# Slot choice for the hidden activations of the last expert in the mixture-of-experts tail

A Trainium2 kernel in Tile, reviewed for correctness before it was run.

## The reference

~~~python
import math
import jax, jax.numpy as jnp
from jax import lax
import numpy as np
D_MODEL = 1024
BATCH = 1
SEQ = 512
DEPTH = 1
D_RNN = 1024
RNN_BLOCKS = 4
RNN_BW = D_RNN // RNN_BLOCKS
CONV_W = 4
LRU_C = 8.0
ATT_GROUPS = ((128, 1), (512, 4), (2048, 16))
N_GROUPS = len(ATT_GROUPS)
ATT_HEADS = 8
ATT_HEAD_DIM = 64
ATT_W = ATT_HEADS * ATT_HEAD_DIM
ATT_BLOCK = 128
OFF_XR = 0
OFF_YR = OFF_XR + D_RNN
OFF_Q = OFF_YR + D_RNN
OFF_K = OFF_Q + N_GROUPS * ATT_W
OFF_V = OFF_K + N_GROUPS * ATT_W
OFF_GA = OFF_V + N_GROUPS * ATT_W
OFF_GB = OFF_GA + D_MODEL
N_IN = OFF_GB + D_MODEL
N_EXPERTS = 32
TOP_K = 4
D_FF = D_MODEL
SWIGLU_ALPHA = 1.702
SWIGLU_LIMIT = 7.0
MOE_BLOCK = 128
PLE_DIM = 256
ALPHA = (2.0 * DEPTH) ** 0.25
BETA = (8.0 * DEPTH) ** -0.25
LN_EPS = 1e-5
kernel_name = 'hybrid_rglru_dilated_attn_moe_deepnorm'
def _layer_norm(x, g, b):
    xf = x.astype(jnp.float32)
    mu = jnp.mean(xf, axis=-1, keepdims=True)
    var = jnp.mean(jnp.square(xf - mu), axis=-1, keepdims=True)
    y = (xf - mu) * lax.rsqrt(var + LN_EPS)
    return (y * g.astype(jnp.float32) + b.astype(jnp.float32)).astype(x.dtype)
def _causal_conv(x, w, b):
    C = x.shape[-1]
    y = lax.conv_general_dilated(x, w[:, None, :].astype(x.dtype), window_strides=(1,),
                                 padding=((CONV_W - 1, 0),),
                                 dimension_numbers=('NWC', 'WIO', 'NWC'),
                                 feature_group_count=C)
    return y + b.astype(x.dtype)
def _rg_lru(xc, w_rg, b_rg, w_ig, b_ig, lam):
    B, S, C = xc.shape
    xf = xc.astype(jnp.float32)
    xb = xf.reshape(B, S, RNN_BLOCKS, RNN_BW)
    r = jax.nn.sigmoid(jnp.einsum('bsnc,ncd->bsnd', xb, w_rg.astype(jnp.float32)).reshape(B, S, C) + b_rg)
    i = jax.nn.sigmoid(jnp.einsum('bsnc,ncd->bsnd', xb, w_ig.astype(jnp.float32)).reshape(B, S, C) + b_ig)
    log_a = -LRU_C * r * jax.nn.softplus(-lam.astype(jnp.float32))
    a = jnp.exp(log_a)
    bx = jnp.sqrt(-jnp.expm1(2.0 * log_a)) * (i * xf)
    def combine(left, right):
        a1, b1 = left
        a2, b2 = right
        return a1 * a2, a2 * b1 + b2
    _, h = lax.associative_scan(combine, (a, bx), axis=1)
    return h.astype(xc.dtype)
def _dilated_window_attention(q, k, v, dilation, n_back):
    B, S, H, Dh = q.shape
    L = S // dilation
    nb = -(-L // ATT_BLOCK)
    Lp = nb * ATT_BLOCK
    def split(t):
        t = t.reshape(B, L, dilation, H, Dh).transpose(0, 2, 1, 3, 4).reshape(B * dilation, L, H, Dh)
        t = jnp.pad(t, ((0, 0), (0, Lp - L), (0, 0), (0, 0)))
        return t.reshape(B * dilation, nb, ATT_BLOCK, H, Dh)
    def with_prev(t):
        prev = jnp.pad(t[:, :-1], ((0, 0), (1, 0), (0, 0), (0, 0), (0, 0)))
        return jnp.concatenate([prev, t], axis=2)
    qb = split(q)
    kw = with_prev(split(k))
    vw = with_prev(split(v))
    s = jnp.einsum('bnqhd,bnkhd->bnhqk', qb, kw,
                   preferred_element_type=jnp.float32) * (Dh ** -0.5)
    qi = jnp.arange(ATT_BLOCK)[:, None]
    kj = jnp.arange(2 * ATT_BLOCK)[None, :]
    diff = ATT_BLOCK + qi - kj
    kpos = (jnp.arange(nb) * ATT_BLOCK - ATT_BLOCK)[:, None, None] + kj[None]
    valid = (diff >= 0)[None] & (diff <= n_back)[None] & (kpos >= 0)
    s = jnp.where(valid[None, :, None], s, -jnp.inf)
    lse = jax.nn.logsumexp(s, axis=-1)
    pr = jnp.exp(s - lse[..., None])
    o = jnp.einsum('bnhqk,bnkhd->bnqhd', pr.astype(vw.dtype), vw)
    o = o.reshape(B * dilation, Lp, H, Dh)[:, :L]
    o = o.reshape(B, dilation, L, H, Dh).transpose(0, 2, 1, 3, 4).reshape(B, S, H, Dh)
    lse = lse.transpose(0, 1, 3, 2).reshape(B * dilation, Lp, H)[:, :L]
    lse = lse.reshape(B, dilation, L, H).transpose(0, 2, 1, 3).reshape(B, S, H)
    return o, lse
def _mixer(u, w_in, conv_w, conv_b, w_rg, b_rg, w_ig, b_ig, lru_lambda, w_rnn_out, w_att_out, w_out):
    B, S, _ = u.shape
    z = u @ w_in
    xr, yr, q_all, k_all, v_all, ga, gb = jnp.split(
        z, [OFF_YR, OFF_Q, OFF_K, OFF_V, OFF_GA, OFF_GB], axis=-1)
    h = _rg_lru(_causal_conv(xr, conv_w, conv_b), w_rg, b_rg, w_ig, b_ig, lru_lambda)
    y_a = (jax.nn.gelu(yr) * h) @ w_rnn_out
    outs, lses = [], []
    for gi, (window, dil) in enumerate(ATT_GROUPS):
        sl = slice(gi * ATT_W, (gi + 1) * ATT_W)
        shp = (B, S, ATT_HEADS, ATT_HEAD_DIM)
        o, lse = _dilated_window_attention(q_all[..., sl].reshape(shp), k_all[..., sl].reshape(shp),
                                           v_all[..., sl].reshape(shp), dil, window // dil)
        outs.append(o)
        lses.append(lse)
    wts = jax.nn.softmax(jnp.stack(lses), axis=0)
    o = jnp.einsum('gbsh,gbshd->bshd', wts.astype(u.dtype), jnp.stack(outs))
    y_b = o.reshape(B, S, ATT_W) @ w_att_out
    merged = jax.nn.sigmoid(ga) * y_a + jax.nn.sigmoid(gb) * y_b
    return merged @ w_out
def _moe(x, w_router, b_router, w_gate, b_gate, w_up, b_up, w_down, b_down):
    B, S, D = x.shape
    T = B * S
    xt = x.reshape(T, D)
    logits = (xt @ w_router).astype(jnp.float32) + b_router.astype(jnp.float32)
    top_v, top_e = lax.top_k(logits, TOP_K)
    gates = jax.nn.softmax(top_v, axis=-1)
    flat_e = top_e.reshape(-1)
    flat_g = gates.reshape(-1)
    A = T * TOP_K
    order = jnp.argsort(flat_e)
    e_sorted = flat_e[order]
    counts = jnp.bincount(flat_e, length=N_EXPERTS)
    padded = (counts + MOE_BLOCK - 1) // MOE_BLOCK * MOE_BLOCK
    pend = jnp.cumsum(padded)
    pstart = pend - padded
    cstart = jnp.cumsum(counts) - counts
    dest = pstart[e_sorted] + (jnp.arange(A) - cstart[e_sorted])
    n_blk = -(-A // MOE_BLOCK) + N_EXPERTS
    P = n_blk * MOE_BLOCK
    buf_tok = jnp.zeros((P,), jnp.int32).at[dest].set((order // TOP_K).astype(jnp.int32))
    buf_w = jnp.zeros((P,), jnp.float32).at[dest].set(flat_g[order])
    blk_expert = jnp.minimum(jnp.searchsorted(pend, jnp.arange(n_blk) * MOE_BLOCK, side='right'),
                             N_EXPERTS - 1)
    xb = xt[buf_tok].reshape(n_blk, MOE_BLOCK, D)
    def expert_block(args):
        xe, e = args
        g = xe @ w_gate[e] + b_gate[e]
        up = xe @ w_up[e] + b_up[e]
        g = jnp.minimum(g, SWIGLU_LIMIT)
        up = jnp.clip(up, -SWIGLU_LIMIT, SWIGLU_LIMIT)
        hdn = (up + 1.0) * (g * jax.nn.sigmoid(SWIGLU_ALPHA * g))
        return hdn @ w_down[e] + b_down[e]
    yb = lax.map(expert_block, (xb, blk_expert)).reshape(P, D)
    y = jnp.zeros((T, D), jnp.float32).at[buf_tok].add(yb.astype(jnp.float32) * buf_w[:, None])
    return y.astype(x.dtype).reshape(B, S, D)
def setup_inputs(seed: int = 0) -> dict:
    key = jax.random.key(seed)
    ks = jax.random.split(key, 32)
    L = DEPTH
    nrm = lambda k, shape, scale: jax.random.normal(k, shape, jnp.float32) * scale
    col_scale = jnp.ones((N_IN,), jnp.float32).at[OFF_V:OFF_GA].set(BETA)
    u = jax.random.uniform(ks[10], (L, D_RNN), jnp.float32, 0.9, 0.999)
    s = u ** (1.0 / LRU_C)
    lru_lambda = jnp.log(s) - jnp.log1p(-s)
    return {
        'x': nrm(ks[0], (BATCH, SEQ, D_MODEL), 1.0),
        'p': nrm(ks[1], (DEPTH, BATCH, SEQ, PLE_DIM), 1.0),
        'w_in': nrm(ks[2], (L, D_MODEL, N_IN), D_MODEL ** -0.5) * col_scale,
        'conv_w': nrm(ks[3], (L, CONV_W, D_RNN), CONV_W ** -0.5),
        'conv_b': nrm(ks[4], (L, D_RNN), 0.01),
        'w_rg': nrm(ks[5], (L, RNN_BLOCKS, RNN_BW, RNN_BW), RNN_BW ** -0.5),
        'b_rg': nrm(ks[6], (L, D_RNN), 0.01),
        'w_ig': nrm(ks[7], (L, RNN_BLOCKS, RNN_BW, RNN_BW), RNN_BW ** -0.5),
        'b_ig': nrm(ks[8], (L, D_RNN), 0.01),
        'lru_lambda': lru_lambda,
        'w_rnn_out': nrm(ks[11], (L, D_RNN, D_MODEL), D_RNN ** -0.5),
        'w_att_out': nrm(ks[12], (L, ATT_W, D_MODEL), ATT_W ** -0.5),
        'w_out': nrm(ks[13], (L, D_MODEL, D_MODEL), BETA * D_MODEL ** -0.5),
        'ln1_g': 1.0 + nrm(ks[14], (L, D_MODEL), 0.02),
        'ln1_b': nrm(ks[15], (L, D_MODEL), 0.02),
        'w_router': nrm(ks[16], (L, D_MODEL, N_EXPERTS), D_MODEL ** -0.5),
        'b_router': nrm(ks[17], (L, N_EXPERTS), 0.01),
        'w_gate': nrm(ks[18], (L, N_EXPERTS, D_MODEL, D_FF), BETA * D_MODEL ** -0.5),
        'b_gate': nrm(ks[19], (L, N_EXPERTS, D_FF), 0.01),
        'w_up': nrm(ks[20], (L, N_EXPERTS, D_MODEL, D_FF), BETA * D_MODEL ** -0.5),
        'b_up': nrm(ks[21], (L, N_EXPERTS, D_FF), 0.01),
        'w_down': nrm(ks[22], (L, N_EXPERTS, D_FF, D_MODEL), BETA * D_FF ** -0.5),
        'b_down': nrm(ks[23], (L, N_EXPERTS, D_MODEL), 0.01),
        'ln2_g': 1.0 + nrm(ks[24], (L, D_MODEL), 0.02),
        'ln2_b': nrm(ks[25], (L, D_MODEL), 0.02),
        'w_ple': nrm(ks[26], (L, PLE_DIM, D_MODEL), BETA * PLE_DIM ** -0.5),
        'w_ple_gate': nrm(ks[27], (L, D_MODEL, D_MODEL), D_MODEL ** -0.5),
        'b_ple_gate': nrm(ks[28], (L, D_MODEL), 0.01),
        'ln3_g': 1.0 + nrm(ks[29], (L, D_MODEL), 0.02),
        'ln3_b': nrm(ks[30], (L, D_MODEL), 0.02),
    }
def reference(x, p, w_in, conv_w, conv_b, w_rg, b_rg, w_ig, b_ig, lru_lambda, w_rnn_out,
              w_att_out, w_out, ln1_g, ln1_b, w_router, b_router, w_gate, b_gate, w_up, b_up,
              w_down, b_down, ln2_g, ln2_b, w_ple, w_ple_gate, b_ple_gate, ln3_g, ln3_b):
    for i in range(DEPTH):
        h = _mixer(x, w_in[i], conv_w[i], conv_b[i], w_rg[i], b_rg[i], w_ig[i], b_ig[i],
                   lru_lambda[i], w_rnn_out[i], w_att_out[i], w_out[i])
        x = _layer_norm(ALPHA * x + h, ln1_g[i], ln1_b[i])
        h = _moe(x, w_router[i], b_router[i], w_gate[i], b_gate[i], w_up[i], b_up[i],
                 w_down[i], b_down[i])
        x = _layer_norm(ALPHA * x + h, ln2_g[i], ln2_b[i])
        ple = (p[i] @ w_ple[i]) * jax.nn.sigmoid(x @ w_ple_gate[i] + b_ple_gate[i])
        x = _layer_norm(ALPHA * x + ple, ln3_g[i], ln3_b[i])
    return x
_first_inputs = setup_inputs
def setup_inputs(seed=0):
    import zlib
    import numpy as np
    out = dict(_first_inputs(seed))
    spreads = {}
    factors = {'conv_b': 5.434,
     'b_rg': 64.0,
     'b_ig': 64.0,
     'b_router': 20.13,
     'b_gate': 29.774,
     'b_up': 58.675,
     'b_down': 8.0,
     'ln2_g': 8.414,
     'ln2_b': 8.269,
     'b_ple_gate': 64.0,
     'ln3_g': 8.591,
     'ln3_b': 8.116}
    for name, (base, spread) in spreads.items():
        noise = np.random.default_rng([zlib.crc32(name.encode()), seed]).standard_normal(out[name].shape)
        drawn = base * np.exp(spread * noise) if base else spread * noise
        out[name] = __import__('jax').numpy.asarray(drawn.astype(out[name].dtype))
    for name, factor in factors.items():
        out[name] = (out[name] * factor).astype(out[name].dtype)
    return out
_narrow_inputs = setup_inputs
def setup_inputs(seed=0):
    out = dict(_narrow_inputs(seed))
    wider = {'b_rg': 3.32, 'ln2_g': 3.21, 'ln2_b': 3.21, 'b_ple_gate': 12.0, 'ln3_g': 3.3, 'ln3_b': 3.3}
    for name, times in wider.items():
        mean = out[name].mean()
        out[name] = (mean + times * (out[name] - mean)).astype(out[name].dtype)
    return out
_drawn_inputs = setup_inputs
def setup_inputs(seed=0):
    import zlib
    import numpy as np
    out = dict(_drawn_inputs(seed))
    spreads = {}
    factors = {}
    for name, (base, spread) in spreads.items():
        noise = np.random.default_rng([zlib.crc32(name.encode()), seed]).standard_normal(out[name].shape)
        drawn = base * np.exp(spread * noise) if base else spread * noise
        out[name] = __import__('jax').numpy.asarray(drawn.astype(out[name].dtype))
    for name, factor in factors.items():
        out[name] = (out[name] * factor).astype(out[name].dtype)
    return out
~~~

## The kernel before

This version deadlocked:

~~~text
DeadlockException: Deadlock detected!
Tile hh_15024 (needed by I-15028, InstActivation from kernel.py::38) is waiting for a slot of tag 'hh' (without tag= or offset=, a tile's tag is its name) of pool 'mw' (bufs=1); all of that tag's slots are held by hh_15006.
Tile wraw_14966 (needed by I-14967, InstDMACopy from kernel.py::1056) is waiting for a slot of tag 'wraw' (without tag= or offset=, a tile's tag is its name) of pool 'w' (bufs=2); all of that tag's slots are held by wraw_14962, wraw_14964.
If the tiles on a line above must be live at the same time, raise bufs= for their tag or give some of them another tag.
  line 1215, in kernel: with tile.TileContext(nc) as tc:
~~~

Parts that the change does not touch are left out, as marked.

~~~python
import math
from collections import deque
from contextlib import ExitStack
import concourse.bass as bass
import concourse.tile as tile
from concourse import mybir
from concourse.masks import make_identity
F32 = mybir.dt.float32
F32R = mybir.dt.float32r
BF16 = mybir.dt.bfloat16
I32 = mybir.dt.int32
U32 = mybir.dt.uint32
AF = mybir.ActivationFunctionType
OP = mybir.AluOpType
AX = mybir.AxisListType
PSUM = bass.MemoryType.PSUM
S = 512
D = 1024
KT = D // 128
R = 4
HEADS = 8
NG = 3
AW = 512
OFF_XR, OFF_YR, OFF_Q, OFF_K, OFF_V, OFF_GA, OFF_GB = 0, 1024, 2048, 3584, 5120, 6656, 7680
E = 32
TOP = 4
PLE = 256
SM = 64
ALPHA = 2.0 ** 0.25
EPS = 1e-5
NEG = -1e30
# ... lines 32 to 45 left out
def build(tc, a, out):
    nc = tc.nc
    V, A, T = [InOrder(tc, engine) for engine in (nc.vector, nc.scalar, nc.tensor)]
    G = nc.gpsimd
    w_in = a["w_in"][0]
    def hi_lo(hi, lo, src):
        A.activation(hi, src, AF.Copy)
        V.tensor_tensor(lo, src, hi.bitcast(F32), op=OP.subtract)
    def mm3(ps, lhs, rhs, first, last):
        T.matmul(ps, lhs[0], rhs[0], start=first, stop=False)
# ... lines 56 to 62 left out
    const = top.enter_context(tc.tile_pool(name="const", bufs=1))
    ident = const.tile([128, 128], F32, name="ident")
    make_identity(nc, ident)
    dram = top.enter_context(tc.tile_pool(name="dram", bufs=1, space=bass.MemoryType.DRAM))
    tab = dram.tile([S, D], F32, name="tab")
    gtab = dram.tile([S, E], F32, name="gtab")
    yall = dram.tile([E * 128, D], F32, name="yall")
    pled = dram.tile([S, D], F32, name="pled")
    phase1 = stack()
    wp = phase1.enter_context(tc.tile_pool(name="w", bufs=2))
    def w_load(parts, kt=KT):
        n = sum(p.shape[1] for p in parts)
        raw = wp.tile([128, kt, n], F32, name="wraw", bufs=2)
# ... lines 76 to 81 left out
    def w_split(raw, into=None):
        _, kt, n = raw.shape
        if into is None:
            into = [wp.tile([128, kt, n], F32R, name=name) for name in ("whi", "wlo")]
# ... lines 86 to 98 left out
    bgu = const.tile([128, D], F32R, name="bgu")
    bdn = const.tile([128, D], F32R, name="bdn")
    xt_st = stack()
    xtp = xt_st.enter_context(tc.tile_pool(name="xt", bufs=1))
    xth = xtp.tile([128, KT, S], F32R, name="xth")
    xtl = xtp.tile([128, KT, S], F32R, name="xtl")
# ... lines 105 to 111 left out
    op_ = o_st.enter_context(tc.tile_pool(name="o", bufs=1))
    def o_tile(p, dt=F32):
        return op_.tile([128, S], dt, name=f"o{p}", tag=f"o{p}")
    def gh_tile(n, dt=F32):
        return op_.tile([128, 2, S], dt, name=f"gh{n}", tag=f"gh{n}")
    ot = [o_tile(p) for p in range(4)]
    att = stack()
    ap_ = att.enter_context(tc.tile_pool(name="att", bufs=2))
    mk = att.enter_context(tc.tile_pool(name="mask", bufs=1))
    dr = att.enter_context(tc.tile_pool(name="attd", bufs=2, space=bass.MemoryType.DRAM))
    ps_p = att.enter_context(tc.tile_pool(name="psp", bufs=2, space=PSUM))
    ps_s = att.enter_context(tc.tile_pool(name="pss", bufs=2, space=PSUM))
    ps_t = att.enter_context(tc.tile_pool(name="pst", bufs=2, space=PSUM))
    ps_o = att.enter_context(tc.tile_pool(name="pso", bufs=1, space=PSUM))
    mask0 = mk.tile([128, 256], F32, name="mask0")
    mask12 = mk.tile([128, 2, 128], F32, name="mask12")
    with tc.tile_pool(name="mtmp", bufs=1) as mt:
        di = mt.tile([128, 256], I32, name="di")
        G.iota(di, pattern=[[-1, 256]], base=128, channel_multiplier=1)
        df = mt.tile([128, 256], F32, name="df")
        V.tensor_copy(df, di)
        d4 = mt.tile([128, 128], I32, name="d4")
        V.tensor_scalar(d4, di[:, 128:], 3, None, op0=OP.bitwise_and)
        d4f = mt.tile([128, 128], F32, name="d4f")
        V.tensor_copy(d4f, d4)
        t0 = mt.tile([128, 256], F32, name="t0")
# ... lines 138 to 147 left out
    def qkv_items(p, st):
# ... lines 149 to 155 left out
        def qk_item(n, ps=None):
            if n == 0:
                st["q"] = ap_.tile([128, NG, S], F32, name="q")
                st["k"] = ap_.tile([128, NG, 2, S], F32, name="k")
# ... lines 160 to 163 left out
            if ps is None:
                if n % 2 == 0:
                    st["w"] = w_unit([cols(off, g) for off, g, _ in todo[n:n + 2]])
                ps = ps_p.tile([128, S], F32, name="pp")
                project(ps, st["w"], n % (st["w"][0].shape[2] // 128))
            todo[n][2](todo[n][1], ps)
        def v_item(n, first):
            key = "v0" if first else "v12"
            if n == 0:
                st["w"] = w_unit([cols(OFF_V, 0, 256)] if first else [cols(OFF_V, 1), cols(OFF_V, 2)])
                st[key] = ap_.tile([128, R, 256], F32, name=key)
            ps = ps_p.tile([128, 2, 256], F32, name="pp")
# ... lines 176 to 185 left out
    def gate_items():
        w = []
        def item(c):
            if c % 2 == 0:
                w.append(w_unit([w_in[:, OFF_YR + c * 128:OFF_YR + c * 128 + 256]]))
            ps = ps_p.tile([128, S], F32, name="pp")
# ... lines 192 to 194 left out
    def att_a(p, n, st):
        if n == 0:
            st["st"] = ap_.tile([128, 2, R, 4], F32, name="st")
            st["u"] = ap_.tile([128, 2, R, 2, 64], F32, name="u")
# ... lines 199 to 201 left out
        s0 = ps_s.tile([128, 2, 256], F32, name="s")
# ... lines 203 to 205 left out
        s12 = ps_s.tile([128, 2, 256], F32, name="s")
# ... lines 207 to 209 left out
        nm = ap_.tile([128, 2, 2], F32, name="nm")
        for side, (s, mask, c) in enumerate(((s0, mask0, lo), (s12, mask12.rearrange("p a b -> p (a b)"), 0))):
            m = ap_.tile([128, 2, 256], F32, name=f"sm{side}")
# ... lines 213 to 220 left out
        if n == R - 1:
            t = st["other"] = ap_.tile([128, 2, R, 4], F32, name="other")
            d = [dr.tile([S, 4], F32, name=f"d{side}") for side in range(2)]
# ... lines 224 to 229 left out
    def att_b(n, sm):
        pts = []
        for side in range(2):
            bs = range(2) if n or side else (1,)
            tp = ps_t.tile([128, 2, 2, 128], F32, name="pt")
            for h in range(2):
                for b in bs:
                    T.transpose(tp[:, h, b], sm[side][:, h, b * 128:b * 128 + 128], ident)
            pt = ap_.tile([128, 2, 2, 128], F32, name=f"pt{side}")
# ... lines 239 to 245 left out
    def att_c(p, n, st, pts):
        o = ps_o.tile([128, 2, 2, 64], F32, name="o")
        v0 = sts[p - p % 2]["v0"]
        for h in range(2):
            c = p % 2 * 128 + h * 64
            for b in range(2) if n else (1,):
                T.matmul(o[:, 0, h], pts[0][:, h, b], v0[:, n - 1 + b, c:c + 64], start=b == 0 or n == 0, stop=b == 1)
        for h in range(2):
            for g in range(2):
# ... lines 255 to 257 left out
    def att_d(p, st):
        own, other = st["st"], st["other"]
        top_ = ap_.tile([128, 2, R, 2], F32, name="top")
        V.tensor_tensor(top_, own[..., 0:2], other[..., 0:2], op=OP.max)
        e = ap_.tile([128, 2, 2, R, 2], F32, name="e")
        z = ap_.tile([128, 2, R, 2], F32, name="z")
# ... lines 264 to 273 left out
        oT = ps_o.tile([128, S], F32, name="oT")
# ... lines 275 to 290 left out
    for q in range(4):
        for kk in range(2):
            k = 2 * q + kk
            tp = ps_t.tile([128, S], F32, name="pt")
# ... lines 295 to 297 left out
        if q == 0:
            w = w_split(raw[0])
            ps = ps_p.tile([128, S], F32, name="pp")
# ... lines 301 to 330 left out
    mgp = mg_st.enter_context(tc.tile_pool(name="mg", bufs=1, side="right"))
    def mg_tile(j, c, dt=F32):
        return mgp.tile([128, S], dt, name=f"mg{j}_{c}", tag=f"mg{j}_{c}")
# ... lines 334 to 336 left out
    fp = mid.enter_context(tc.tile_pool(name="mid", bufs=2))
    oth = fp.tile([128, 4, S], F32R, name="oth", bufs=1)
    ghh = fp.tile([128, KT, S], F32R, name="ghh", bufs=1)
    otl, ghl = [], []
    mid_ps = stack()
    ps_p = mid_ps.enter_context(tc.tile_pool(name="psp", bufs=4, space=PSUM))
    ps_g = mid_ps.enter_context(tc.tile_pool(name="psg", bufs=4, space=PSUM))
    rnn = stack()
    r1 = rnn.enter_context(tc.tile_pool(name="rnn1", bufs=1))
    rp = rnn.enter_context(tc.tile_pool(name="rnn", bufs=2))
    pr = r1.tile([64, 128], F32, name="pr")
# ... lines 348 to 350 left out
    tp = ps_g.tile([128, 64], F32, name="pg")
    T.transpose(tp, pr, ident[:64, :64])
    par = r1.tile([128, 8, 8], F32, name="par")
    V.tensor_copy(par.rearrange("p j c -> p (j c)"), tp)
    lam = par[:, 7]
    sp = {n: r1.tile([128, 8], F32, name="sp_" + n) for n in ("z", "d", "w", "w2", "s", "m", "c", "c4")}
# ... lines 357 to 372 left out
    def rnn_in(n, w):
        xc[n] = rp.tile([128, 2, S], F32, name="xc")
        xcs[n] = [rp.tile([128, 2, S], F32R, name=name, bufs=1) for name in ("xch", "xcl")]
        for m in range(2):
            c = 2 * n + m
            ps = ps_p.tile([128, S], F32, name="pp")
            project(ps, w, m)
            xr = rp.tile([128, S + 3], F32, name="xr")
# ... lines 381 to 387 left out
    def rnn_out(n, w):
        r, g, q = [rp.tile([128, 2, S], F32, name="t_" + k, bufs=1) for k in "rgq"]
        for j, (t, row) in enumerate(((g, 6), (r, 5))):
            for m in range(2):
                c = slice(j * 256 + m * 128, j * 256 + m * 128 + 128)
                ps = ps_g.tile([128, S], F32, name="pg")
# ... lines 394 to 416 left out
    def gate(j, u, w):
        for m in range(2):
            ps = ps_p.tile([128, S], F32, name="pp")
# ... lines 420 to 434 left out
    bt = bt_st.enter_context(tc.tile_pool(name="bt", bufs=1))
    braw = bt.tile([128, 2, D], F32, name="braw")
# ... lines 437 to 449 left out
    lor = bt.tile([128, D], F32R, name="lor")
# ... lines 451 to 455 left out
    def branch(w, u, src, g, after):
        kt = len(src[1])
        for m in range(2):
            c = slice(m * 128, m * 128 + 128)
            ps = ps_p.tile([128, S], F32, name="pp")
            for k in range(kt):
                mm3(ps, (w[0][:, k, c], w[1][:, k, c]), (src[0][:, k], src[1][k]), k == 0, k == kt - 1)
            V.tensor_tensor(g[2 * u + m], g[2 * u + m], ps, op=OP.mult)
            after(2 * u + m)
    def merge(c):
        g = fp.tile([128, S], F32, name="g")
# ... lines 467 to 481 left out
    w3 = ring.enter_context(tc.tile_pool(name="w3", bufs=1))
    wr_p = ring.enter_context(tc.tile_pool(name="ring", bufs=2))
    mo = stack()
    mp = mo.enter_context(tc.tile_pool(name="moe1", bufs=1))
# ... lines 486 to 488 left out
    def w_pair(shape):
        w_n[0] += 1
        pool = w3 if w_n[0] % 3 == 0 else wp
        return [pool.tile(shape, F32R, name=name) for name in ("whi", "wlo")]
    def slot(tag, shape, dt=F32):
        pool, m = slots[tag]
        return pool.tile(shape, dt, name=tag, tag=tag, bufs=m)
    def next_slot(shape):
# ... lines 497 to 505 left out
    perm = mp.tile([1, E], I32, name="perm")
    def load_next(n=4):
        for _ in range(min(n, len(loads))):
            e, k, q = loads.popleft()
            t = next_slot([128, 2, D])
            if e and e not in regs:
                regs[e] = nc.values_load(perm[0:1, e:e + 1], engines=[mybir.EngineType.SP], min_val=0, max_val=E - 1,
                                         skip_runtime_bounds_check_because="a permutation of the experts")
            src = srcs[k][bass.ds(regs[e], 1)].rearrange("o (p k) f -> p (o k) f", k=KT) if e else \
                srcs[k][0].rearrange("(p k) f -> p k f", k=KT)
            nc.sync.dma_start(t, src[:, 2 * q:2 * q + 2])
            mats[e, k, q] = t
    x1_st = stack()
    x1p = x1_st.enter_context(tc.tile_pool(name="x1", bufs=1))
    rt = x1_st.enter_context(tc.tile_pool(name="rt", bufs=2))
    acc = mp.tile([128, R, D], F32, name="acc")
    x1 = acc
    epst = mp.tile([128, 1], F32, name="epst")
    V.memset(epst, EPS)
    ps_r = ps_g
    def bcast(ap, shape):
        return ap.to_broadcast(shape)
    def row(src):
        return src.rearrange("(o d) -> o d", o=1)
    def norm(pool, x, st, g, b):
        mv = pool.tile([128, 2], F32, name="mv", bufs=2)
        V.bn_aggr(mv, st)
        rs = pool.tile([128, 1], F32, name="rs", bufs=2)
# ... lines 534 to 537 left out
    ln1 = x1p.tile([128, 2, D], F32, name="ln1")
# ... lines 539 to 542 left out
    st1 = x1p.tile([128, R, 4, 6], F32, name="st1")
    wro = x1p.tile([128, KT, E], F32, name="wro")
    nc.sync.dma_start(wro, a["w_router"][0].rearrange("(p k) e -> p k e", k=KT))
    bro = x1p.tile([E, 1], F32, name="bro")
    nc.sync.dma_start(bro, a["b_router"][0].rearrange("(e o) -> e o", o=1))
    ie = x1p.tile([128, E], F32, name="ie")
    G.iota(ie, pattern=[[1, E]], base=0, channel_multiplier=0, allow_small_or_imprecise_dtypes=True)
    ip = mp.tile([128, 1], F32, name="ip")
    G.iota(ip, pattern=[[0, 1]], base=0, channel_multiplier=1, allow_small_or_imprecise_dtypes=True)
    ip2 = mp.tile([128, 1], F32, name="ip2")
    V.tensor_scalar(ip2, ip, 63.5, -64.0, op0=OP.is_gt, op1=OP.mult)
    V.tensor_tensor(ip2, ip2, ip, op=OP.add)
    two = mp.tile([128, SM], F32, name="two")
    V.tensor_tensor(two, ident[:, 0:SM], ident[:, SM:128], op=OP.add)
    first = mp.tile([128, 1], F32R, name="first")
    V.memset(first.bitcast(F32), 0.0)
    V.memset(first.bitcast(F32)[0:1], 1.0)
    pick = mp.tile([128, E], F32R, name="pick")
    V.memset(pick.bitcast(F32), 0.0)
    pickb = {k: mp.tile([128, E], F32R, name="pick_" + k) for k in "gu"}
    for t in pickb.values():
        V.memset(t.bitcast(F32), 0.0)
    half = x1p.tile([E, E // 2, 2], F32, name="half")
    V.memset(half[:, :, 0], 1.0)
    V.memset(half[:, :, 1], 0.5)
    selb = mp.tile([128, 128], F32R, name="selb")
    V.memset(selb.bitcast(F32)[96:128], 0.0)
    V.memset(selb.bitcast(F32)[96:98], 1.0)
    mT = x1p.tile([E, S], F32, name="mT")
    one = x1p.tile([E, 1], F32, name="one")
    V.memset(one, 1.0)
    eidx = x1p.tile([E, 1], F32, name="eidx")
    V.tensor_scalar(eidx, ip[0:E], 0.25, None, op0=OP.add)
    own = x1p.tile([E, 1], F32, name="own")
    V.scalar_tensor_tensor(own, ident[0:E, 0:1], -1e5, ip[0:E], op0=OP.mult, op1=OP.add)
    gst = mp.tile([96, S], F32R, name="gst")
    cum = mp.tile([128, S], F32R, name="cum")
    V.memset(cum.bitcast(F32), 0.0)
    gd = x1p.tile([128, R, E], F32, name="gd")
    ohs = mp.tile([128, R, TOP, E], F32, name="ohs")
    evs = mp.tile([128, R, TOP], F32, name="evs")
    picks = []
    def route(r):
        c = slice(r * 128, r * 128 + 128)
        xt1 = rt.tile([128, KT, 128], F32, name="xt1", bufs=1)
        xv = x1[:, r].rearrange("p (q k) -> p k q", k=KT)
        for j in range(2):
            tp = ps_r.tile([128, 4, 128], F32, name="pg")
# ... lines 591 to 596 left out
        lp = ps_r.tile([E, 128], F32, name="pg")
        for k in range(KT):
            T.matmul(lp, wro[:, k], xt1[:, k], start=k == 0, stop=k == KT - 1)
        lT = rt.tile([E, 128], F32, name="lT")
        A.activation(lT, lp, AF.Identity, bias=bro)
        lq = ps_r.tile([128, E], F32, name="pg")
        T.transpose(lq, lT, ident[:E, :E])
        lg = rt.tile([128, E], F32, name="lg")
        V.tensor_copy(lg, lq)
        v8 = rt.tile([128, 8], F32, name="v8", bufs=R)
        i8 = rt.tile([128, 8], U32, name="i8")
        V.max(v8, lg)
        V.max_index(i8, v8, lg)
        idf = rt.tile([128, TOP], F32, name="idf")
# ... lines 611 to 614 left out
        mm = rt.tile([128, E], F32, name="mm")
        V.tensor_reduce(mm, oh.rearrange("p k e -> p e k"), axis=AX.X, op=OP.add)
        tq = ps_r.tile([E, 128], F32, name="pg")
# ... lines 618 to 620 left out
    def weigh(r):
        v8, oh, ev = picks[r], rt.tile([128, TOP, E], F32, name="oh"), evs[:, r]
        sh = [128, TOP, E]
        nv = rt.tile([128, 1], F32, name="nv")
        V.tensor_scalar(nv, v8[:, 0:1], -1.0, None, op0=OP.mult)
        es = rt.tile([128, 1], F32, name="es")
# ... lines 627 to 637 left out
    def index(e, cb=None, junk=None):
        if cb is None:
            cb = ps_y.tile([128, S], F32, name="py")
            junk = cb
        T.matmul(cb, bcast(pick[:, e:e + 1] if e else first, [128, 128]), cum, start=True, stop=True)
        pos = mp.tile([128, 1], F32, name="pos", bufs=5)
        V.tensor_scalar(junk, cb, ip2 if small(e) else ip, None, op0=OP.is_le, op1=OP.add, accum_out=pos)
        idx = mp.tile([128, 1], I32, name="idx", bufs=3)
        V.tensor_copy(idx, pos)
        sel[e] = [pos, idx]
    def fetch(into, src, idx, n=128):
        G.indirect_dma_start(out=into[:n], out_offset=None, in_=src,
                             in_offset=bass.IndirectOffsetOnAxis(ap=idx[:n], axis=0),
                             bounds_check=src.shape[0] - 1, oob_is_err=False)
    def gather(e):
        idx = sel[e][1]
# ... lines 654 to 657 left out
        if on_chip(e):
            wtg = mp.tile([128, E], F32, name="wtg", bufs=2)
# ... lines 660 to 669 left out
    pT = [x1p.tile([128, 2, S], F32R, name=f"pT{j}") for j in range(2)]
    for k in range(2):
        tp = ps_r.tile([128, S], F32, name="pg")
# ... lines 673 to 676 left out
    for r in range(R):
        t = slice(r * 128, r * 128 + 128)
        for u in range(4):
            c = slice(u * 256, u * 256 + 256)
            ps = ps_p.tile([128, 256], F32, name="pp")
# ... lines 682 to 691 left out
    mr = mr_st.enter_context(tc.tile_pool(name="mr", bufs=2, side="right"))
    slots["ring2"] = (mr, 2)
    xg = mr.tile([128, D], F32, name="xg", bufs=1)
    G.memset(xg, 0.0)
    xgs = mr.tile([128, D], F32, name="xgs", bufs=1)
# ... lines 697 to 703 left out
    index(0, ps_r.tile([128, S], F32, name="pg"), rt.tile([128, S], F32, name="xt1", bufs=1))
    gather(0)
    def col(name):
        return x1p.tile([E, 1], F32, name=name)
    n_e = cum.bitcast(F32)[0:E, S - 1:S]
    key, keyq, rank, pos_e, t16, cap = [col(n) for n in ("key", "keyq", "rank", "pos_e", "t16", "cap")]
    ones = x1p.tile([E, 128], F32, name="ones")
    V.memset(ones, 1.0)
    V.tensor_scalar(key, n_e, 32.0, own, op0=OP.mult, op1=OP.subtract)
    V.tensor_scalar(keyq, key, 0.25, None, op0=OP.add)
    def across(v, n):
        dg = x1p.tile([E, E], F32, name="dg", bufs=2)
        V.tensor_scalar(dg, ident[:E, :E], v, None, op0=OP.mult)
        ps = ps_r.tile([n, E], F32, name="pg")
        T.matmul(ps, ones[:, 0:n], dg, start=True, stop=True)
        return ps
    jk = x1p.tile([E, E], F32, name="jk")
    V.tensor_scalar(jk, across(key, E), keyq, None, op0=OP.is_gt, op1=OP.add, accum_out=rank)
    V.tensor_scalar(t16, rank, E / 2 - 0.5, None, op0=OP.is_gt)
    V.tensor_scalar(pos_e, t16, float(1 - E), None, op0=OP.mult)
    V.scalar_tensor_tensor(pos_e, rank, 2.0, pos_e, op0=OP.mult, op1=OP.add)
    V.tensor_scalar(cap, t16, float(SM - 128), 128.0, op0=OP.mult, op1=OP.add)
    V.tensor_scalar(pick[0:E], ie[0:E], pos_e, None, op0=OP.is_equal)
    pk = pick.bitcast(F32)[0:E]
    tq = ps_r.tile([1, E], F32, name="pg")
    T.matmul(tq, eidx, pk, start=True, stop=True)
    V.tensor_copy(perm, tq)
    hv = half.rearrange("e a b -> e (a b)")
    V.tensor_tensor(pickb["g"][0:E], pk, hv, op=OP.mult)
    for k, p in (("g", E), ("u", 2 * E), ("u", 3 * E)):
        V.tensor_copy(pickb[k][p:p + E], pickb["g"].bitcast(F32)[0:E])
    V.tensor_tensor(t16, n_e, cap, op=OP.subtract)
    tq = ps_r.tile([1, E], F32, name="pg")
    T.transpose(tq, t16, ident[:E, :E])
    big = mp.tile([1, 1], F32, name="big")
    V.tensor_reduce(big, tq, axis=AX.X, op=OP.max)
    V.tensor_scalar(big, big, 0.0, None, op0=OP.max)
    bigi = mp.tile([1, 1], I32, name="bigi")
    V.tensor_copy(bigi, big)
    capd = dram.tile([E, 1], F32, name="capd")
    G.dma_start(capd, cap)
    rows = mp.tile([128, 3, E], F32, name="rows")
    V.tensor_copy(rows[:, 0], across(pos_e, 128))
    V.tensor_copy(rows[:, 2], across(cap, 128))
    V.tensor_scalar(rows[:, 1], rows[:, 0], 128.0, -1.0, op0=OP.mult, op1=OP.add)
    cT = x1p.tile([128, R, E], F32, name="cT")
    for r in range(R):
        tq = ps_r.tile([128, E], F32, name="pg")
        T.transpose(tq, cum.bitcast(F32)[0:E, r * 128:r * 128 + 128], ident[:E, :E])
        V.tensor_copy(cT[:, r], tq)
    sh = [128, R, E]
    far = x1p.tile(sh, F32, name="far")
    V.tensor_tensor(far, cT, bcast(rows[:, 2:3], sh), op=OP.is_gt)
    V.scalar_tensor_tensor(cT, far, 8192.0, cT, op0=OP.mult, op1=OP.add)
    V.tensor_tensor(cT, cT, bcast(rows[:, 1:2], sh), op=OP.add)
    yrow = x1p.tile([128, R * TOP], F32, name="yrow")
    for r in range(R):
        where = rt.tile([128, TOP, E], F32, name="oh")
        V.tensor_tensor(where, ohs[:, r], bcast(cT[:, r:r + 1], [128, TOP, E]), op=OP.mult)
        V.tensor_reduce(yrow[:, r * TOP:r * TOP + TOP], where, axis=AX.X, op=OP.add)
    ev = evs.rearrange("p r k -> p (r k)")
    V.scalar_tensor_tensor(ev, yrow, float((E - 2) * 128) - 0.5, ev, op0=OP.is_lt, op1=OP.mult)
    yidx = mp.tile([128, R * TOP], I32, name="yidx")
    V.tensor_copy(yidx, yrow)
    for r in range(R):
        c = slice(r * 128, r * 128 + 128)
        tq = ps_r.tile([E, 128], F32, name="pg")
        T.transpose(tq, gd[:, r], ident)
        A.activation(gst[0:E, c], tq, AF.Copy)
        A.activation(gst[E:2 * E, c], tq, AF.Copy)
        V.tensor_tensor(gst[2 * E:3 * E, c], tq, gst[0:E, c].bitcast(F32), op=OP.subtract)
    pv = w_pair([128, 4, 512])
    for r in range(R):
        c = slice(r * 128, r * 128 + 128)
        for j in range(2):
            h = slice(512 * j, 512 * j + 512)
            ps = ps_p.tile([128, 512], F32, name="pp")
            for k in range(2):
                mm3(ps, (pT[0][:, k, c], pT[1][:, k, c]), (pw[0][:, k, h], pw[1][:, k, h]), k == 0, k == 1)
            A.activation(pv[j][:, r].bitcast(F32), ps, AF.Copy)
            nc.sync.dma_start(pled[c, h], pv[j][:, r].bitcast(F32))
    load_next(2)
    x1_st.close()
    mid_ps.close()
    wk_st = stack()
    mw = wk_st.enter_context(tc.tile_pool(name="mw", bufs=2))
    ps_g = wk_st.enter_context(tc.tile_pool(name="psg", bufs=1, space=PSUM))
    ps_u = wk_st.enter_context(tc.tile_pool(name="psu", bufs=1, space=PSUM))
    ps_y = wk_st.enter_context(tc.tile_pool(name="psy", bufs=2, space=PSUM))
    ps_t = wk_st.enter_context(tc.tile_pool(name="pst", bufs=1, space=PSUM))
    HS = [slice(0, 512), slice(512, 1024)]
    iS = mw.tile([128, S], F32, name="iS", bufs=1)
    G.iota(iS, pattern=[[1, S]], base=0, channel_multiplier=0, allow_small_or_imprecise_dtypes=True)
    def turn(name, src, n, whole=False):
        pool = mw if n else mr
        into = [pool.tile([128, KT, 128], F32 if whole else F32R, name=name + p, bufs=1) for p in ("h" if whole else "hl")]
        v = src.rearrange("p (q k) -> p k q", k=KT)
        tp = ps_t.tile([128, KT, 128], F32, name="pt")
        for k in range(KT):
            T.transpose(tp[:, k], v[:, k], ident)
        for j in range(2):
            c = slice(4 * j, 4 * j + 4)
            if whole:
                A.activation(into[0][:, c], tp[:, c], AF.Copy)
            else:
                hi_lo(into[0][:, c], into[1][:, c], tp[:, c])
        return into
    def halves(name, src):
        t = mw.tile([128, KT, 128], F32R, name=name + "h", bufs=1)
        hi_lo(t[:, :, 0:SM], t[:, :, SM:], src)
        return [t]
    def take(e):
        if on_chip(e):
            wt = mw.tile([128, 1], F32, name="wt")
            junk = mw.tile([128, E], F32, name="oh", bufs=1)
            V.scalar_tensor_tensor(junk, rows[:, 0], float(e), sel[e][2], op0=OP.is_equal, op1=OP.mult, accum_out=wt)
            sel[e][1] = wt
        if small(e):
            tp = ps_t.tile([128, KT, 128], F32, name="pt")
            v = xgs.rearrange("p (q k) -> p k q", k=KT)
            for k in range(KT):
                T.transpose(tp[:, k], v[:, k], ident)
            xT[e] = halves("x", tp[:, :, 0:SM])
        else:
            xT[e] = turn("x", xg, 0)
    def fold(ps):
        s = mw.tile([128, KT, 128], F32, name="gs", bufs=1)
        for j, h in enumerate(HS):
            A.activation(s[:, :, j * 64:j * 64 + 64], ps[:, h].rearrange("p (q k) -> p k q", k=KT), AF.Copy)
        def to_psum():
            tp = ps_t.tile([128, KT, SM], F32, name="pt")
            for k in range(KT):
                T.matmul(tp[:, k], s[:, k], two, start=True, stop=True)
            return tp
        return to_psum
    def times(ps, lhs, key, bias=None, between=None):
        e = key[0]
        whole = lhs[0].dtype == F32 or key == (E - 1, "d")
        if bias is not None:
            for h in HS:
                T.matmul(ps[:, h], bcast(pickb[bias][:, e:e + 1], [128, 128]), bgu[:, h], start=True, stop=False)
        for q in range(4):
            raw = mats.pop((*key, q))
            if not whole:
                hi, lo = w_pair([128, 2, D])
                if e >= 0:
                    hi_lo(hi, lo, raw)
                else:
                    for kk, part in enumerate(raw):
                        hi_lo(hi[:, kk], lo[:, kk], part)
                terms = ((lhs[0], hi), (lhs[0], lo)) + tuple((x, hi) for x in lhs[1:])
            else:
                terms = ((lhs[0].bitcast(F32), raw),)
            for kk in range(2):
                k = 2 * q + kk
                for n, (x, w) in enumerate(terms):
                    for h in HS:
                        T.matmul(ps[:, h], x[:, k], w[:, kk, h],
                                 start=bias is None and k == 0 and n == 0,
                                 stop=k == KT - 1 and n == len(terms) - 1)
            if e >= 0:
                load_next(1)
            if between:
                between(q)
    C7 = 7.0 / (1.0 + math.exp(-1.702 * 7.0))
    xT, sg, hT, ys = {}, {}, {}, {}
    def gate_mm(e, between=None):
        ps = ps_g.tile([128, D], F32, name="pg")
        times(ps, xT[e], (e, "g"), "g", between)
        if small(e):
            sg[e] = fold(ps)
            return
        sg[e] = mw.tile([128, D], F32, name="sg", bufs=1)
        for h in HS:
            A.activation(sg[e][:, h], ps[:, h], AF.Gelu_apprx_sigmoid)
    def gelu(e):
        tp = sg[e]()
        sg[e] = mw.tile([128, KT, SM], F32, name="sg", bufs=1)
        A.activation(sg[e], tp, AF.Gelu_apprx_sigmoid)
    def up_mm(e, between):
        ps = ps_u.tile([128, D], F32, name="pu")
        times(ps, xT.pop(e), (e, "u"), "u", between)
        if small(e):
            return fold(ps)
        s = sg.pop(e)
        for h in HS:
            V.tensor_scalar(ps[:, h], ps[:, h], 8.0, -6.0, op0=OP.min, op1=OP.max)
        for h in HS:
            V.scalar_tensor_tensor(s[:, h], s[:, h], C7, ps[:, h], op0=OP.min, op1=OP.mult)
        return s
    def hidden(e, up):
        if small(e):
            tp, s = up(), sg.pop(e)
            V.tensor_scalar(tp, tp, 8.0, -6.0, op0=OP.min, op1=OP.max)
            V.scalar_tensor_tensor(s, s, C7, tp, op0=OP.min, op1=OP.mult)
            hT[e] = halves("h", s)
        else:
            hT[e] = turn("h", up, 1, e == E - 2)
    def finish(ps, pos, wt, names=("yh", "gs", "xh")):
        yh, yl, put = [mw.tile([128, n], F32R, name=name, bufs=1) for name, n in zip(names, (D, D, S))]
        V.tensor_scalar(put, iS, pos, None, op0=OP.is_equal)
        for h in HS:
            A.activation(yh[:, h], ps[:, h], AF.Copy, scale=wt)
            V.scalar_tensor_tensor(yl[:, h], ps[:, h], wt, yh[:, h].bitcast(F32), op0=OP.mult, op1=OP.subtract)
        return yh, yl, put
    def down_mm(e, between=None):
        if e == E - 1:
            ps = ps_g.tile([128, D], F32, name="pg")
        else:
            ps = TwoBanks([ps_y.tile([128, 512], F32, name="py") for _ in range(2)])
        times(ps, hT.pop(e), (e, "d"), None, between)
        if e == E - 2:
            ys[e] = finish(ps, *sel.pop(e)[:2], ("hh", "hl", "sg"))
        elif e == E - 1:
            ys[e] = finish(ps, *sel.pop(e)[:2])
        elif small(e):
            y, low = [mw.tile([SM, D], F32, name=name, bufs=1) for name in ("yh", "gs")]
            for h in HS:
                A.activation(low[:, h], ps[:, h][SM:], AF.Copy)
                V.tensor_tensor(y[:, h], ps[:, h][:SM], low[:, h], op=OP.add)
            G.dma_start(yall[e * 128:e * 128 + SM], y)
        else:
            y = mw.tile([128, D], F32, name="yh", bufs=1)
            for h in HS:
                A.activation(y[:, h], ps[:, h], AF.Copy)
            G.dma_start(yall[e * 128:e * 128 + 128], y)
    def place(ps, e, r, h, first, last):
        yh, yl, put = ys[e]
        c = slice(r * 128, r * 128 + 128)
        T.matmul(ps, put[:, c], yh[:, h], start=first, stop=False)
        T.matmul(ps, put[:, c], yl[:, h], start=False, stop=last)
    got = {}
    def bring(r, k):
        n = r * TOP + k
        if n % 2 == 0:
            got[n // 2] = slot(("ringb", "ring")[n // 2 % 2], [128, 2, D])
        fetch(got[n // 2][:, n % 2], yall, yidx[:, n:n + 1])
    def add(r, k):
        n = r * TOP + k
        V.scalar_tensor_tensor(acc[:, r], got[n // 2][:, n % 2], evs[:, r, k:k + 1], acc[:, r], op0=OP.mult, op1=OP.add)
    def in_up(e, q):
        if q == 2 and e + 1 < E:
            take(e + 1)
            if e + 2 < E:
                gather(e + 2)
        if q == 3 and e + 3 < E:
            index(e + 3)
        if e == E - 2:
            if q == 0:
                for tag in ("ringb", "ringb", "ring", "ring"):
                    order.remove(tag)
            for n in (2 * q, 2 * q + 1):
                bring(n // TOP, n % TOP)
    def in_gate(e, q, up):
        if e == 1:
            V.tensor_scalar(acc[:, q], acc[:, q], ALPHA, None, op0=OP.mult)
        if q == (1 if small(e) else 2):
            hidden(e, up)
        if e == E - 2:
            add(0, q)
            bring(2, q)
    def in_down_mm(e, q):
        if q == 1 and small(e + 1):
            gelu(e + 1)
    def in_last_up(q):
        add(1, q)
        bring(3, q)
    index(1)
    most = nc.values_load(bigi[0:1, 0:1], min_val=0, max_val=S,
                          skip_runtime_bounds_check_because="a count of tokens")
    with tc.If(most > 0):
        cumd = dram.tile([E, S], F32, name="cumd")
        eyed = dram.tile([E, E], F32, name="eyed")
        nc.sync.dma_start(cumd, cum.bitcast(F32)[0:E])
        nc.sync.dma_start(eyed, ident[0:E, 0:E])
        sl, sl0 = [mw.tile([128, 1], F32, name=name, bufs=1) for name in ("sl", "sl0")]
        for b in range((S - SM) // 128 + 1):
            V.tensor_scalar(sl0, ip, float(b * 128), None, op0=OP.add)
            with tc.For_i(0, E, 1) as e:
                de = bass.ds(e, 1)
                cb = mw.tile([128, S], F32, name="hl", bufs=1)
                nc.sync.dma_start(cb, cumd[de].to_broadcast([128, S]))
                nc.sync.dma_start(sl, capd[de].to_broadcast([128, 1]))
                V.tensor_tensor(sl, sl, sl0, op=OP.add)
                pos = mw.tile([128, 1], F32, name="gpos", bufs=1)
                V.tensor_scalar(cb, cb, sl, None, op0=OP.is_le, op1=OP.add, accum_out=pos)
                idx = mw.tile([128, 1], I32, name="gidx", bufs=1)
                V.tensor_copy(idx, pos)
                fetch(xg, tab, idx)
                wtg = mw.tile([128, E], F32, name="gwtg", bufs=1)
                V.memset(wtg, 0.0)
                fetch(wtg, gtab, idx)
                oh = mw.tile([128, E], F32, name="oh", bufs=1)
                nc.sync.dma_start(oh, eyed[de].to_broadcast([128, E]))
                wt = mw.tile([128, 1], F32, name="gwt", bufs=1)
                V.tensor_tensor(oh, oh, wtg, op=OP.mult)
                V.tensor_reduce(wt, oh, axis=AX.X, op=OP.add)
                lhs = turn("x", xg, 0)
                h = mw.tile([128, D], F32, name="sg", bufs=1)
                for k, bias in (("g", "b_gate"), ("u", "b_up"), ("d", None)):
                    src = srcs[k][de].rearrange("o (p k) f -> p (o k) f", k=KT)
                    for q in range(4):
                        mats[-1, k, q] = [mw.tile([128, D], F32, name=name, bufs=1) for name in ("xh", "gs")]
                        for kk, t in enumerate(mats[-1, k, q]):
                            G.dma_start(t, src[:, 2 * q + kk])
                    ps = {"g": ps_g, "u": ps_u, "d": ps_g}[k].tile([128, D], F32, name={"g": "pg", "u": "pu", "d": "pg"}[k])
                    times(ps, lhs, (-1, k))
                    if bias:
                        br = mw.tile([128, D], F32, name="yh", bufs=1)
# ... lines 1013 to 1022 left out
                for r in range(R):
                    for c in HS:
                        ps = ps_y.tile([128, 512], F32, name="py")
# ... lines 1026 to 1042 left out
    WG = [128, KT, 256]
# ... lines 1044 to 1046 left out
    for u in range(4):
        t = slot("ring2", WG) if u < 2 else w3.tile(WG, F32, name=("whi", "wlo")[u - 2])
# ... lines 1049 to 1052 left out
    def ln_rows(names, tag):
# ... lines 1054 to 1056 left out
        return t[:, 0], t[:, 1]
    def rows_of(src, tag):
        got = []
        for r in range(R):
            if r % 2 == 0:
                t = slot(tag, [128, 2, D])
            nc.sync.dma_start(t[:, r % 2], src[r * 128:r * 128 + 128])
            got.append(t[:, r % 2])
        return got
# ... lines 1066 to 1070 left out
    def wg_split(u):
        if u < 2:
            pair = [wp.tile(WG, F32R, name=name) for name in ("whi", "wlo")]
        elif u == 2:
            pair = [slot("ring2", WG, F32R) for _ in range(2)]
        else:
            pair = [w3.tile(WG, F32R, name="whi"), wg_lo]
# ... lines 1078 to 1088 left out
    sums = [ps_u.tile([128, D], F32, name="pu"), TwoBanks([ps_y.tile([128, 512], F32, name="py") for _ in HS])]
# ... lines 1090 to 1092 left out
    tiny = mp.tile([128, 1], F32, name="tiny")
# ... lines 1094 to 1102 left out
    part = mp.tile([128, 2, R, 2], F32, name="part")
    rest = mp.tile([128, 2, R, 3], F32, name="rest")
    st3 = mp.tile([128, 4, 6], F32, name="st3")
    def place_last(r):
        if r == 2:
            sums.append(ps_g.tile([128, D], F32, name="pg"))
        elif r == 3:
            sums.append(TwoBanks([ps_y.tile([128, 512], F32, name="py") for _ in HS]))
# ... lines 1111 to 1142 left out
    def embed_block(r):
        g = mw.tile([128, D], F32, name="sg", bufs=1)
# ... lines 1145 to 1159 left out
    for r in range(R - 1):
        pss.append((ps_g if r % 2 else ps_u).tile([128, D], F32, name="pg" if r % 2 else "pu"))
# ... lines 1162 to 1178 left out
    ps4 = [ps_g.tile([128, D], F32, name="pg"), ps_t.tile([128, D], F32, name="pt")]
    ps4 = [ps[:, 0:256] for ps in ps4 + [ps_y.tile([128, 512], F32, name="py") for _ in range(2)]]
    for u in range(4):
        c = slice(u * 256, u * 256 + 256)
        columns(r, u, ps4[u], xs[r])
        if u == 0:
# ... lines 1185 to 1187 left out
            g = mw.tile([128, D], F32, name="sg", bufs=1)
        embed(r, ps4[u], c, g)
        V.bn_stats(st3[:, u], acc[:, r, c])
    mv = mp.tile([128, 2], F32, name="mv", bufs=2)
    rs = mp.tile([128, 1], F32, name="rs", bufs=2)
# ... lines 1193 to 1202 left out
def kernel(**inputs):
# ... lines 1204 to 1208 left out
    for name, value in inputs.items():
        v = np.ascontiguousarray(value)
        arrays[f"in_{name}_dram"] = v
        args[name] = nc.dram_tensor(f"in_{name}_dram", v.shape, mybir.dt.from_np(v.dtype),
                                    kind="ExternalInput").ap()
    out = nc.dram_tensor("out_0_dram", (1, S, D), F32, kind="ExternalOutput").ap()
# ... lines 1215 to 1219 left out
~~~

## The change

The last two experts stay on chip: `finish` keeps the weighted output of expert E-2 in the `hh`, `hl` and `sg` slots of pool `mw` until the placement matmuls read it. The hidden activations of expert E-1 must be live at the same time, so they can no longer share the single `hh` slot. `halves` gains a `pool` argument, and `hidden(E - 1)` now writes its packed hi/lo tile into the `xh` slot of pool `mr`. That slot last held the transposed input of expert E-2, which is finished by then, so no SBUF is added.

~~~diff
--- before.py
+++ after.py
@@ -807,10 +807,10 @@
                 A.activation(into[0][:, c], tp[:, c], AF.Copy)
             else:
                 hi_lo(into[0][:, c], into[1][:, c], tp[:, c])
         return into
-    def halves(name, src):
-        t = mw.tile([128, KT, 128], F32R, name=name + "h", bufs=1)
+    def halves(name, src, pool=None):
+        t = (pool or mw).tile([128, KT, 128], F32R, name=name + "h", bufs=1)
         hi_lo(t[:, :, 0:SM], t[:, :, SM:], src)
         return [t]
     def take(e):
         if on_chip(e):
@@ -895,9 +895,9 @@
         if small(e):
             tp, s = up(), sg.pop(e)
             V.tensor_scalar(tp, tp, 8.0, -6.0, op0=OP.min, op1=OP.max)
             V.scalar_tensor_tensor(s, s, C7, tp, op0=OP.min, op1=OP.mult)
-            hT[e] = halves("h", s)
+            hT[e] = halves("x", s, mr) if e == E - 1 else halves("h", s)
         else:
             hT[e] = turn("h", up, 1, e == E - 2)
     def finish(ps, pos, wt, names=("yh", "gs", "xh")):
         yh, yl, put = [mw.tile([128, n], F32R, name=name, bufs=1) for name, n in zip(names, (D, D, S))]
~~~

## The check

The check is the build for the chip, then a run in the instruction-level simulator with its race detector on. The run must end, and the outputs must be finite and agree with the reference within bounds. The ways it can end:

A. it passes
B. a data race: two accesses to the same memory (SBUF, PSUM or DRAM) that nothing orders, a PSUM bank conflict among them
C. a semaphore race: a wait that different increments can meet, or an increment or clear that is not ordered with a wait and can change what the wait sees
D. deadlock or hang: instructions wait on each other for ever, whether the build finds the cycle, the simulator stops, or the run times out
E. NaN or inf turns up in an output or on the way
F. wrong values: finite, but they differ from the reference by more than the check allows
G. a read of memory that was never written or still holds another tile's data, or an access out of bounds
H. the build refuses the kernel: no space, an operand or instruction that the hardware rules do not allow, or a check of the builder such as low-precision accumulation
I. the chip stops the program with an error

## The review, before the run

**What the deadlock was.** The waiting tile is `hh_15024`, first written by I-15028, an activation. In `finish` three tiles are made, then `V.tensor_scalar(put, ...)`, then `A.activation(yh[:, h], ...)`. That is exactly four numbers after the first tile. `halves` would show a gap of one, and `turn` ten or more. So the waiter is `yh` of expert 30, with names `("hh", "hl", "sg")`.

The holder `hh_15006` comes 18 numbers earlier. It fits `hT[31]` from `halves("h", s)`, issued during or just before `down_mm(30)`. The `sg` tag agrees: `put` of expert 30 also takes `sg`, whose earlier owner `sg[31]` is last read in `hidden(31)`. The report names no `sg` waiter, so `hidden(31)` precedes `finish(30)`.

The readers of `hT[31]` are the matmuls of `down_mm(31)`. The tensor queue is in order and evidently reaches an instruction that needs expert 30's output first, most likely `place(..., E - 2, ...)`. That closes the cycle, and moving `hT[31]` off `hh` cuts it.

**New slot, `mr`/`xh`, bufs=1.** Its visible writers are `turn("x", xg, 0)` for large experts, the overflow loop, and now `hidden(31)`. Its last owner before the change's use is `xT[30]`. `up_mm(30)` pops that tile and reads it before `gate_mm(31)`. `take(31)` sees a small expert and writes `mw`'s `xh`, so `mr`'s is free. Shape `[128, KT, 128]` and F32R match the existing tag, so neither space nor dtype changes.

**Lifetime of `mr`.** `slot("ring2", WG)` and `wg_split` with u == 2 still use it in the tail, so the pool is open at `hidden(31)`. Omitted lines could write `xh` again; the visible tail does not.

**`hh` after the change.** `hT[30]` (whole, F32) is read by the 16 matmuls of `down_mm(30)`. `finish(30)` writes `hh` after those matmuls fill its PSUM. No later owner is visible.

**`finish(31)`: `yh`, `gs`, `xh` in `mw`.** `yh` was expert 29's row buffer and frees once its DMA to `yall` is done. `gs` was the fold of `up_mm(31)`, read by `to_psum` in `hidden(31)`. `xh` was `xT[31]`, read by `up_mm(31)`. None depends on a later instruction.

**The second line of the report.** The `wraw` waiter, from line 1056, is a DMA in `ln_rows`. Its two holders look like weights of expert 31, which `down_mm(31)` consumes. This should be a consequence of the first wait and clear with it.

**PSUM.** `down_mm(31)` takes `pg` after the gate fold, `sums[0]` takes `pu` after the up fold, and `sums[1]` takes both `py` banks after `finish(30)` reads them. Accumulation groups start once per 512-column half, hence once per bank. The Trainium skill's "PSUM — Partial Sum Buffer" page says a starting matmul clears bits for the whole bank, so this is safe.

**Numerics.** `hi_lo` gets the same views as before. The down projection of expert 31 takes the whole path, with `lhs[0].bitcast(F32)` against raw weights. Rows 0-63 hold the high part and 64-127 the low part. `ip2` gives both halves the same slot, so `put` sums them. Only the address differs.

**Races.** Tile derives the order for `mr`/`xh` from accesses, and no manual synchronisation changed.

**Least trusted place.** The tail after `finish(30)` has never been scheduled in this form. `put` of expert 30 holds `sg` until its last placement, r == 3, while `embed_block` also wants `sg`. `place_last(3)` needs both `py` banks back. If the first embed came in vector order before the norm that frees `sums[1]`, a new cycle would form. The call order is omitted, but the separate `place_last` and `embed_block` steps suggest placement goes first. Zero-weight rows fetched from `yall` for the two on-chip experts also rely on omitted initialisation.

Chances: A 62%, B 4%, C 1%, D 15%, E 3%, F 7%, G 4%, H 3%, I 1%.

Forecast: A

## The result

The version produced NaN or inf.

~~~text
NonfiniteError: yall_67 has 6144 nan elements, 4.6875% of the runs that the gather moves
~~~

## The repair

A later version passed the same check. Against the failing version:

~~~diff
--- before.py
+++ after.py
@@ -60,19 +60,19 @@
         stacks.append(ExitStack())
         return stacks[-1]
     top = stack()
     const = top.enter_context(tc.tile_pool(name="const", bufs=1))
     ident = const.tile([128, 128], F32, name="ident")
     make_identity(nc, ident)
     dram = top.enter_context(tc.tile_pool(name="dram", bufs=1, space=bass.MemoryType.DRAM))
     tab = dram.tile([S, D], F32, name="tab")
     gtab = dram.tile([S, E], F32, name="gtab")
-    yall = dram.tile([E * 128, D], F32, name="yall")
+    yall = dram.tile([(E // 2 - 1) * (128 + SM), D], F32, name="yall")
     pled = dram.tile([S, D], F32, name="pled")
     phase1 = stack()
     wp = phase1.enter_context(tc.tile_pool(name="w", bufs=2))
     def w_load(parts, kt=KT):
         n = sum(p.shape[1] for p in parts)
         raw = wp.tile([128, kt, n], F32, name="wraw", bufs=2)
         c = 0
         for p in parts:
             m = p.shape[1]
@@ -739,36 +739,37 @@
     V.tensor_reduce(big, tq, axis=AX.X, op=OP.max)
     V.tensor_scalar(big, big, 0.0, None, op0=OP.max)
     bigi = mp.tile([1, 1], I32, name="bigi")
     V.tensor_copy(bigi, big)
     capd = dram.tile([E, 1], F32, name="capd")
     G.dma_start(capd, cap)
     rows = mp.tile([128, 3, E], F32, name="rows")
     V.tensor_copy(rows[:, 0], across(pos_e, 128))
     V.tensor_copy(rows[:, 2], across(cap, 128))
-    V.tensor_scalar(rows[:, 1], rows[:, 0], 128.0, -1.0, op0=OP.mult, op1=OP.add)
+    V.tensor_scalar(rows[:, 1], rows[:, 2], -0.5, SM - 1.0, op0=OP.mult, op1=OP.add)
+    V.scalar_tensor_tensor(rows[:, 1], rows[:, 0], (128 + SM) / 2, rows[:, 1], op0=OP.mult, op1=OP.add)
     cT = x1p.tile([128, R, E], F32, name="cT")
     for r in range(R):
         tq = ps_r.tile([128, E], F32, name="pg")
         T.transpose(tq, cum.bitcast(F32)[0:E, r * 128:r * 128 + 128], ident[:E, :E])
         V.tensor_copy(cT[:, r], tq)
     sh = [128, R, E]
     far = x1p.tile(sh, F32, name="far")
     V.tensor_tensor(far, cT, bcast(rows[:, 2:3], sh), op=OP.is_gt)
     V.scalar_tensor_tensor(cT, far, 8192.0, cT, op0=OP.mult, op1=OP.add)
     V.tensor_tensor(cT, cT, bcast(rows[:, 1:2], sh), op=OP.add)
     yrow = x1p.tile([128, R * TOP], F32, name="yrow")
     for r in range(R):
         where = rt.tile([128, TOP, E], F32, name="oh")
         V.tensor_tensor(where, ohs[:, r], bcast(cT[:, r:r + 1], [128, TOP, E]), op=OP.mult)
         V.tensor_reduce(yrow[:, r * TOP:r * TOP + TOP], where, axis=AX.X, op=OP.add)
     ev = evs.rearrange("p r k -> p (r k)")
-    V.scalar_tensor_tensor(ev, yrow, float((E - 2) * 128) - 0.5, ev, op0=OP.is_lt, op1=OP.mult)
+    V.scalar_tensor_tensor(ev, yrow, yall.shape[0] - 0.5, ev, op0=OP.is_lt, op1=OP.mult)
     yidx = mp.tile([128, R * TOP], I32, name="yidx")
     V.tensor_copy(yidx, yrow)
     for r in range(R):
         c = slice(r * 128, r * 128 + 128)
         tq = ps_r.tile([E, 128], F32, name="pg")
         T.transpose(tq, gd[:, r], ident)
         A.activation(gst[0:E, c], tq, AF.Copy)
         A.activation(gst[E:2 * E, c], tq, AF.Copy)
         V.tensor_tensor(gst[2 * E:3 * E, c], tq, gst[0:E, c].bitcast(F32), op=OP.subtract)
@@ -915,24 +916,24 @@
         if e == E - 2:
             ys[e] = finish(ps, *sel.pop(e)[:2], ("hh", "hl", "sg"))
         elif e == E - 1:
             ys[e] = finish(ps, *sel.pop(e)[:2])
         elif small(e):
             y, low = [mw.tile([SM, D], F32, name=name, bufs=1) for name in ("yh", "gs")]
             for h in HS:
                 A.activation(low[:, h], ps[:, h][SM:], AF.Copy)
                 V.tensor_tensor(y[:, h], ps[:, h][:SM], low[:, h], op=OP.add)
-            G.dma_start(yall[e * 128:e * 128 + SM], y)
+            G.dma_start(yall[e // 2 * (128 + SM) + 128:e // 2 * (128 + SM) + 128 + SM], y)
         else:
             y = mw.tile([128, D], F32, name="yh", bufs=1)
             for h in HS:
                 A.activation(y[:, h], ps[:, h], AF.Copy)
-            G.dma_start(yall[e * 128:e * 128 + 128], y)
+            G.dma_start(yall[e // 2 * (128 + SM):e // 2 * (128 + SM) + 128], y)
     def place(ps, e, r, h, first, last):
         yh, yl, put = ys[e]
         c = slice(r * 128, r * 128 + 128)
         T.matmul(ps, put[:, c], yh[:, h], start=first, stop=False)
         T.matmul(ps, put[:, c], yl[:, h], start=False, stop=last)
     got = {}
     def bring(r, k):
         n = r * TOP + k
         if n % 2 == 0:
~~~

## Which parts matter

Each of these was run through the same check:

- the repair without its part at lines 765 to 765 (from `V.scalar_tensor_tensor(ev, yrow, float((E - 2) * 128) - 0.5, ev, op0=O`) of the failing version: passed the check
- only the part of the repair at lines 69 to 69 (from `yall = dram.tile([E * 128, D], F32, name="yall")`) of the failing version: was refused by the build ("IndexError: slice (Some(2816), Some(2944), None) for dimension 0 is out of range [0, 2880] for [2880, 1024] /   line 1216, in kernel: build(tc, args, out) /   line 1038, in build: down_mm(e, lambda q: in_down_mm(e, q))")
- the repair without its part at lines 748 to 748 (from `V.tensor_scalar(rows[:, 1], rows[:, 0], 128.0, -1.0, op0=OP.mult, op1=`) of the failing version: gave wrong values ("output 0 (1, 512, 1024): relative error 1.734e-01 (under 2e-2 is asked for); farthest at (0, 259, 348): 0.6922773122787476 for 10.015604019165039")
- the repair without its part at lines 924 to 924 (from `G.dma_start(yall[e * 128:e * 128 + SM], y)`) of the failing version: was refused by the build ("IndexError: slice (Some(2944), Some(3008), None) for dimension 0 is out of range [0, 2880] for [2880, 1024] /   line 1217, in kernel: build(tc, args, out) /   line 1039, in build: down_mm(e, lambda q: in_down_mm(e, q))")
- the repair without its part at lines 929 to 929 (from `G.dma_start(yall[e * 128:e * 128 + 128], y)`) of the failing version: was refused by the build ("IndexError: slice (Some(2816), Some(2944), None) for dimension 0 is out of range [0, 2880] for [2880, 1024] /   line 1217, in kernel: build(tc, args, out) /   line 1039, in build: down_mm(e, lambda q: in_down_mm(e, q))")
- only the part of the repair at lines 748 to 748 (from `V.tensor_scalar(rows[:, 1], rows[:, 0], 128.0, -1.0, op0=OP.mult, op1=`) of the failing version: produced NaN or inf, as before

## Why

**The fault is in the gather from `yall`, outside the changed lines.** The table is allocated as `yall = dram.tile([E * 128, D], F32, name="yall")`, which is 4096 rows. `down_mm` writes it only in its last two branches. Experts E-2 and E-1 go to `finish` and stay on chip, so rows 3840 to 4095 are never written.

The gather indices still point there. `rows[:, 1]` is `pos_e * 128 - 1`, and `cT` adds the 1-based count of the token within its expert. A token routed to position 30 gets a row from 3840 up, and one routed to position 31 gets a row from 3968 up.

A later line, `V.scalar_tensor_tensor(ev, yrow, float((E - 2) * 128) - 0.5, ...)`, zeroes the weights of those rows. It does not touch `yidx`, which is a plain copy of `yrow`. `fetch` passes `bounds_check=src.shape[0] - 1`, which is 4095, so the rows are in bounds and are moved.

**The number in the message.** A gather moves 128 rows of 1024, or 131072 elements. 6144 is six rows, and 6/128 is 4.6875%. Six tokens in one gather column had an on-chip expert. Had the run continued, a zero weight would not have helped, because NaN times zero is NaN.

Other unwritten rows are ruled out by arithmetic. Odd positions have a cap of 64 and write 64 rows. A token beyond its cap gets 8192 added and falls out of bounds, so the unwritten upper halves are never indexed.

**The changed lines** did what they were for: the build completed and the run reached the gather. The `yall` code was the same in the deadlocked version, whose build stopped first. The repair leaves the `hh`/`xh` change in place.

**The repair** packs two positions into 192 rows, and the table ends at 15 * 192 = 2880. Position 30 now starts at row 2880 and position 31 at 3008, both out of bounds, so with `oob_is_err=False` those rows are not moved. Every row that remains is written. It is a cure: unwritten DRAM is no longer read.

Four parts belong together: the allocation, the `rows[:, 1]` formula and the two writes. The repair without the allocation was not run; by arithmetic, rows 2880 to 3071 would then be in bounds and never written.
- The allocation alone, or the repair without either write, is refused by the build, because the old slices run past 2880.
- Without the new formula the values are wrong (1.734e-01), because the indices follow the old layout.
- The formula alone still gives NaN. In the unpacked table position 2, for example, would index from row 192 up, and nobody writes rows 192 to 255.

**The threshold at line 765** is not needed to pass. Without it, 3839.5 no longer masks rows 2880 to 3071, so nonzero weights meet whatever the skipped rows of `got` hold. That contribution stayed inside the bound. The run does not show what those bytes hold.

**A smaller repair** by the same arithmetic keeps the layout and allocates `yall` with `(E - 2) * 128` rows. The last write, expert 29 at 3712 to 3776, fits, and the existing threshold stays right. Not run.

**Not settled:** which gather raised the error, and how the six rows divide between positions 30 and 31.

## On a chip

By the code, a chip would fetch the same in-bounds, never written DRAM rows and multiply them by a zero weight. Finite leftovers would vanish, but NaN or inf bits would reach `acc` and the output, so the harm depends on what that memory held. Nothing shown says what unwritten DRAM holds.

## The review in hindsight

The review touched the cause and let it go. Its sentence "Zero-weight rows fetched from `yall` for the two on-chip experts also rely on omitted initialisation" names the right rows. It then assumes that an initialisation exists and gives E 3% and G 4%.

The visible lines were enough to raise that chance sharply. `down_mm` writes `yall` only for experts below E-2, `yidx` is copied from unmasked `yrow`, and the bound is `src.shape[0] - 1` with 4096 rows. With two of 32 experts on chip, a gather of 128 rows, one choice of each of 128 tokens, should be expected to hit them. The zero weight offers no protection, since unwritten memory is NaN here and NaN times zero is NaN. Nothing visible saves it; something in the lines left out, such as an initialisation, still could have, so the suspicion stayed open.

Instead, "Least trusted place" went mainly to the `sg` and `py` slots of the tail. The reasoning about the deadlock, the `xh` slot of `mr` and the second line of the report was consistent with the result, because the build completed.

## What to carry to other kernels

A zero weight cannot be trusted to cancel a row that was never written. For each gather, compare the rows its indices can name with the rows that writes cover, and check that the bound excludes the rest. When some producers stop writing to a table, shrink the table or redirect their indices, and keep allocation, index formula and writes consistent with one another. A row that the bound skips leaves its destination as it was, so check what the destination holds and what weight it gets. After a build-time deadlock is cleared, review the untouched code too, since the version that deadlocked never ran.
